# A change to a kernel

A Trainium2 kernel in raw Bass. Each change is traced through the code before it is run; then its result is given, and at the end why.

## The inputs

From the reference program:

~~~python
D_MODEL = 2048
BATCH = 1
SEQ = 256
DEPTH = 2
N_A_LAYERS = DEPTH // 2
N_B_LAYERS = DEPTH - N_A_LAYERS
SSM_WIDTH = D_MODEL // 2
SSM_GROUP = 16
SSM_GROUPS = SSM_WIDTH // SSM_GROUP
SSM_STATE = 64
DT_MIN = 0.001
DT_MAX = 0.1
N_HEADS = 16
HEAD_DIM = 128
N_KV_HEADS = 4
HEADS_PER_KV = N_HEADS // N_KV_HEADS
ATTN_WIDTH = N_HEADS * HEAD_DIM
KV_WIDTH = N_KV_HEADS * HEAD_DIM
N_BRANCH = 3
CMP_BLOCK = 32
CMP_STRIDE = 16
SEL_BLOCK = 64
N_SELECT = 16
WINDOW = 512
Q_BLOCK = 64
B_IN_WIDTH = ATTN_WIDTH * (1 + N_BRANCH) + N_BRANCH * N_HEADS
LN_EPS = 1e-5
DEEPNORM_ALPHA = (2 * DEPTH) ** 0.25
DEEPNORM_BETA = (8 * DEPTH) ** -0.25
MASK_VALUE = -1e30
FORCE_SCORE = 1e6
DEPTH_2 = 1
DIFF_WIDTH = D_MODEL // 2
SB_WIDTH = D_MODEL - DIFF_WIDTH
DIFF_QK_DIM = 64
DIFF_V_DIM = 2 * DIFF_QK_DIM
DIFF_HEADS = DIFF_WIDTH // DIFF_V_DIM
SB_HEAD_DIM = 128
SB_HEADS = SB_WIDTH // SB_HEAD_DIM
D_FF = 4 * D_MODEL
ROPE_THETA = 500000.0
ROPE_FRACTION_DEN = 4
BLOCK_Q = 128
def setup_inputs(seed=0):
    out = dict(first_inputs(seed))
    for name, value in second_inputs(seed + 1).items():
        if name != "x":
            out[name + "_2"] = value
    return out
def setup_inputs(seed=0):
    import zlib
    import numpy as np
    out = dict(_drawn_inputs(seed))
    spreads = {}
    factors = {'a_lam_re': 64.0,
     'a_b_re': 3.596,
     'a_b_im': 3.661,
     'a_c_re': 3.674,
     'a_c_im': 3.496,
     'a_b_glu': 38.178,
     'cmp_pos_k': 61.542,
     'cmp_pos_v': 8.0,
     'lambda_q1_2': 8.0,
     'lambda_k1_2': 8.0}
    for name, (base, spread) in spreads.items():
        noise = np.random.default_rng([zlib.crc32(name.encode()), seed]).standard_normal(out[name].shape)
        drawn = base * np.exp(spread * noise) if base else spread * noise
        out[name] = jnp.asarray(drawn.astype(out[name].dtype))
    for name, factor in factors.items():
        out[name] = (out[name] * factor).astype(out[name].dtype)
    return out
~~~

## The kernel

This version passes the check below. Parts that the changes do not touch are left out, as marked.

~~~python
import math
import numpy as np
import concourse.bass as bass
from concourse import mybir
F32 = mybir.dt.float32
F32R = mybir.dt.float32r
ALU = mybir.AluOpType
ACT = mybir.ActivationFunctionType
AX_X = mybir.AxisListType.X
P = 128
TOK = 256
NT = TOK // P
DM = 2048
KT = DM // P
COLS = 512
SLOTS = 8
# ... lines 17 to 19 left out
CB = SSM_W // P
NST = 32
PH, NB = 4, TOK // 4
QST = NST // 4
# ... lines 24 to 40 left out
U_AIN, U_GLU, U_AOUT, U_KV, U_NSA = 0, 4, 5, 7, 14
# ... lines 42 to 55 left out
        self.eng, self.sem, self.base, self.n = eng, sem, 0, 0
# ... lines 57 to 60 left out
    def wait(self, value=None):
# ... lines 62 to 73 left out
def constants():
# ... lines 75 to 104 left out
    put("steps", np.broadcast_to(PH * np.concatenate([np.arange(8), 8 * np.arange(8)]).astype(np.float32), (P, 16)))
    return c
def build(nc, ins, out):
# ... lines 108 to 113 left out
    def sem(name):
        return ctx.enter_context(nc.semaphore(name))
    K1 = 1024
    RAW = at("raw", [P, SLOTS, 2, COLS], F32, base)
# ... lines 118 to 157 left out
    UT = ssm("u_cols", [P, CB, PH, NB])
# ... lines 159 to 164 left out
    KD = ssm("tap_blocks", [P, 2, 3, P])
    DG = ssm("skip_diagonals", [P, 2, P])
    SP = ssm("ssm_params", [P, 16, NST])
# ... lines 168 to 171 left out
    UP = [at(f"u_phases{i}", [P, QST, NB], F32, placed["y_cols"] + (4 + 2 * i) * K1) for i in range(2)]
    BBC = at("b_powers_compact", [P, 2, QST, PH, 16], F32, placed["z_cols"] + 4 * K1)
# ... lines 174 to 176 left out
    CX = [at(f"c_powers{i}", [P, PH, 2, QST, 2, 16], F32, base + (96 + 8 * i) * K1) for i in range(2)]
# ... lines 178 to 183 left out
    BB = core("b_powers", [P, 2, QST, PH, 2, 16])
# ... lines 185 to 220 left out
    DQ = att("diff_q_cols", [P, 4, TOK])
    DK = att("diff_k_cols", [P, 4, TOK])
    DV = att("diff_v_rows", [P, NT, COLS])
    SQ = att("sb_q_cols", [P, 4, TOK])
    SK = att("sb_k_cols", [P, 4, TOK])
    SV = att("sb_v_rows", [P, NT, COLS])
# ... lines 227 to 239 left out
    LSM = at("lambda_small", [P, 8], F32, base + 207 * K1)
    mlp = region(157 * K1, END)
    SUM = mlp("hidden_sums", [P, 2, COLS])
    HID = mlp("hidden_tmp", [P, 2, COLS])
    GF = mlp("last_gain", [P, DM])
    ACC = [ctx.enter_context(nc.psum_tensor(f"acc{i}", [P, NT, COLS], F32)) for i in range(2)]
    BANKS = [ctx.enter_context(nc.psum_tensor(f"banks{i}", [P, 2, COLS], F32)) for i in range(2)]
    BK = [BANKS[i // 2][:, i % 2, :] for i in range(4)]
    PAIRS = ACC + BANKS
    raw_in = [sem(f"raw_in{i}") for i in range(SLOTS)]
    hi_ready = sem("hi_ready")
    lo_ready = sem("lo_ready")
    slot_used = sem("slot_used")
    acc_free = sem("acc_free")
    act_part = sem("act_part")
    h_ready = sem("h_ready")
    tr_full = sem("tr_full")
    tr_tmp = sem("tr_tmp")
    split_done = sem("split_done")
    x_loaded = sem("x_loaded")
    const_in, params_in, ssm_in = sem("const_in"), sem("params_in"), sem("ssm_in")
    const_rest, xh_ready = sem("const_rest"), sem("xh_ready")
    x_first = [sem(f"x_first{i}") for i in range(4)]
    bc_in, kvp_in, gain_in = sem("bc_in"), sem("kvp_in"), sem("gain_in")
    dve_steps, pool_steps = sem("dve_steps"), sem("pool_steps")
    params_full, params_done = sem("params_full"), sem("params_done")
    rows_ready = sem("rows_ready")
    tile_full, tile_rows = sem("tile_full"), sem("tile_rows")
    out_ready = sem("out_ready")
    stored = sem("stored")
    rows_set = sem("rows_set")
    tab_dve, tab_act = sem("tab_dve"), sem("tab_act")
    zeroed = sem("zeroed")
    glu_bias = sem("glu_bias")
    ring_full, ring_read = sem("ring_full"), sem("ring_read")
    bb_ready, cx_first, cx_ready = sem("bb_ready"), sem("cx_first"), sem("cx_ready")
# ... lines 276 to 281 stand in the diff
    gw_in = sem("gw_in")
    s_full, nm_ready, p_ready = sem("s_full"), sem("nm_ready"), sem("p_ready")
    t_full, pt_ready, o_full, o_read = sem("t_full"), sem("pt_ready"), sem("o_full"), sem("o_read")
    z_tanh, z_used = sem("z_tanh"), sem("z_used")
    rot_raw, rot_full = sem("rot_raw"), sem("rot_full")
    a_full, b_full, c_full = sem("a_full"), sem("b_full"), sem("c_full")
    a_dve, a_act, w_dve = sem("a_dve"), sem("a_act"), sem("w_dve")
    b_act, ss_act, ms_dve, r_pool, on_dve = sem("b_act"), sem("ss_act"), sem("ms_dve"), sem("r_pool"), sem("on_dve")
    sb_full, sb_summed = sem("sb_full"), sem("sb_summed")
    f_dve, f_pool = sem("f_dve"), sem("f_pool")
    sb_abs, sb_act = sem("sb_abs"), sem("sb_act")
    x_rows = sem("x_rows")
    row_squares = sem("row_squares")
    ms_rows, rstd_rows = sem("ms_rows"), sem("rstd_rows")
    lam_in, hn_in = sem("lam_in"), sem("hn_in")
    ln_cols_in, ln_cols = sem("ln_cols_in"), sem("ln_cols")
    root_diag, root_cols, root_tables = sem("root_diag"), sem("root_cols"), sem("root_tables")
    lam_dve, lam_act = sem("lam_dve"), sem("lam_act")
    gelu_done, hid_dve, hid_high, hid_part = sem("gelu_done"), sem("hid_dve"), sem("hid_high"), sem("hid_part")
    natural_done = sem("natural_done")
    last_rows, last_gained, last_scaled = sem("last_rows"), sem("last_gained"), sem("last_scaled")
    def rows_cols(w, row0, col0):
        return w[bass.ds(row0, 2 * P), bass.ds(col0, COLS)].rearrange("(k p) n -> p k n", p=P)
    A_IN, A_GLU, A_OUT, KV_W = ins["a_w_in"][0], ins["a_w_glu"][0], ins["a_w_out"][0], ins["kv_w"]
    B_IN, B_OUT = ins["b_w_in"][0], ins["b_w_out"][0]
    QKV_W, OUT_W, M_IN, M_OUT = ins["w_in_2"][0], ins["w_out_2"][0], ins["w_mlp_in_2"][0], ins["w_mlp_out_2"][0]
    KV_COL = [0, 1, 2, None, 3, 4, 5]
# ... lines 309 to 322 stand in the diff
        def slot(unit, s, src, view=None):
            if isinstance(unit, int) and unit == U_AIN + 1:
                sp.wait_ge(slot_used, s + 1)
            elif not isinstance(unit, int) or unit > 0:
                sp.wait_ge(lo_ready, unit * SLOTS - SLOTS + s + 1)
            dst = RAW[:, s, :, :] if view is None else view
            sp.dma_start(dst, src).then_inc(raw_in[s], 16)
        def unit_wide(unit, w, col0, row0=0):
            for s in range(SLOTS):
                slot(unit, s, rows_cols(w, row0 + 2 * P * s, col0))
        def unit_half(unit, w, col0):
            for s in range(SLOTS):
                slot(unit, s, rows_cols(w, 2 * P * (s % 4), col0 + COLS * (s // 4)))
        x_in = ins["x"][0].rearrange("(t p) d -> p t d", p=P)
        sp.dma_start(CST[:, 0:CONST_FIRST], ins["consts"][:, 0:CONST_FIRST]).then_inc(const_in, 16)
        def x_piece(i):
            cols = slice(i * COLS, (i + 1) * COLS)
            sp.dma_start(X[:, :, cols], x_in[:, :, cols]).then_inc(x_first[i], 16)
        x_piece(0)
        for s in range(SLOTS):
            slot(U_AIN, s, rows_cols(A_IN, 2 * P * s, 0))
            if s in (1, 3, 4):
                x_piece(1 + (1, 3, 4).index(s))
        for i, name in enumerate(("a_b_re", "a_b_im")):
            sp.dma_start(BN[:, i, :, :], ins[name][0].rearrange("(s w) p c -> (w p) s c", w=2)).then_inc(bc_in, 16)
# ... lines 348 to 355 stand in the diff
        sp.wait_ge(slot_used, SLOTS * (U_GLU + 1))
        sp.dma_start(X[:, :, :], x_in).then_inc(x_loaded, 16)
        unit_half(U_AOUT + 1, A_OUT, 2 * COLS)
        for u, c in enumerate(KV_COL):
            if c is not None:
                unit_wide(U_KV + u, KV_W, COLS * c)
                continue
            for s in range(SLOTS):
                w1 = ins["cmp_w1_k" if s < 4 else "cmp_w1_v"]
                src = w1[bass.ds(1024 * (s % 4), 1024), :].rearrange("(i d) e -> d i e", d=HD)
                slot(U_KV + u, s, src, RAW[:, s, :, :].rearrange("p k (i e) -> p (k i) e", e=HD))
        unit_wide(U_NSA, B_IN, 0)
        with sp.Fori(0, 3) as g:
            for j in range(3):
                unit_wide(g * 4 + (U_NSA + 1 + j), B_IN, g * COLS + ZW * (1 + j))
            unit_wide(g * 4 + (U_NSA + 4), B_IN, g * COLS + COLS)
        for j in range(3):
            unit_wide(U_NSA + 13 + j, B_IN, 3 * COLS + ZW * (1 + j))
        for u in range(4):
            unit_wide(U_BOUT + u, B_OUT, COLS * u)
        for n in range(12):
            half, kind = divmod(n, 6)
            unit_wide(U_QKV + n, QKV_W, 1024 * kind + COLS * half)
        for n, (c, k) in enumerate(OUT_ORDER):
            slot(U_WOUT + n // SLOTS, n % SLOTS, rows_cols(OUT_W, 2 * P * k, COLS * c))
        with sp.Fori(0, 4) as q:
            for j in range(4):
                unit_wide(q * 8 + (U_MLP + j), M_IN, q * 2048 + COLS * j)
            for j in range(4):
                unit_wide(q * 8 + (U_MLP + 4 + j), M_OUT, COLS * j, q * 2048)
        for t in range(NT):
            sp.wait_ge(out_ready, t + 1)
            sp.dma_start(out[0, t * P:(t + 1) * P, DM // 2:DM], X[:, t, DM // 2:DM]).then_inc(stored, 16)
        sp.wait_ge(stored, 16 * 2 * NT)
    TR_X, TR_X1, TR_Y, TR_H, TR_MIX, TR_H2 = 0, 8, 16, 24, 32, 48
    @block.tensor
    def _(pe):
# ... lines 393 to 409 left out
        def gemm(unit, group, mode, xh=XH, xl=XL, ready=None, extras=None, s0=0, s1=SLOTS, kt0=0, parity=None):
            g2 = group if parity is None else parity
            if group >= 2:
                pe.wait_ge(acc_free, group - 1)
# ... lines 414 to 466 left out
                kt = 2 * s + j
                for m in range(4):
                    ins_ = nc.tensor.matmul(ACC[0][:, m // 2, (m % 2) * TOK:(m % 2 + 1) * TOK], RAW[:, s, j, m * P:(m + 1) * P],
                                            XF[kt // 8][:, kt % 8, :], start=kt == 0 and m % 2 == 0, stop=kt == KT - 1,
                                            skip_group_check=True)
            ins_.then_inc(slot_used, 1)
        pe.wait_ge(const_in, 16)
        x_turn(0)
        def params_turn(n):
            if n == 0:
                pe.wait_ge(rows_set, 1)
            else:
                pe.wait_ge(params_in, 16 * PARAM_DMAS)
            nc.tensor.transpose(ACC[1][:, n, 0:P], PR[:, 1 - n, :], ID).then_inc(params_full, 1)
        def ring(f):
            if f >= 3:
                pe.wait_ge(ring_read, f - 2)
            return BK[f % 3]
        def c_turn(n):
            bank = ring(C_FILL + n)
            if n == 0:
                pe.wait_ge(bc_in, 64)
                pe.wait_ge(params_done, 2)
                pe.wait_ge(tr_tmp, TR_X + 8)
            for ri in range(2):
                for cb in range(4):
                    for w in range(2):
                        pick = ID.rearrange("p (s w c) -> p s w c", w=2, c=16)[:, :, w, :]
                        o = bank[64 * w:64 * w + 64, (4 * ri + cb) * 64:(4 * ri + cb + 1) * 64].rearrange("p (s c) -> p s c", c=16)
                        ins_ = nc.tensor.matmul(o, CN[:, ri, 4 * n + cb, :], pick, start=True, stop=True)
            ins_.then_inc(ring_full, 1)
        def b_turn(q):
            pe.wait_ge(bb_spread, q + 1)
            for n in range(4):
                bank = ring(b_fill(q, n))
                for j in range(4):
# ... lines 503 to 520 stand in the diff
                    ins_ = nc.tensor.matmul(bank[:, st * NB:(st + 1) * NB], BT[:, st, ri, :], UP[q % 2][:, st, :],
                                            start=True, stop=True)
                ins_.then_inc(ring_full, 1)
        def taps(q):
            pe.wait_ge(cx_first, q + 1)
            pe.wait_ge(cx_spread, q + 1)
            bank = ring(tap_fill(q))
            for cb in range(2):
                for s4 in range(4):
                    st = 4 * cb + s4
                    for ri in range(2):
                        cols = BB[:, ri, st, 0, :, :].rearrange("p w c -> p (w c)")
                        o = bank[32 * s4:32 * s4 + 32, 96 * cb:96 * cb + 96].rearrange("p (d c) -> p d c", d=3)
                        ins_ = nc.tensor.matmul(o, cols, CX[q % 2][:, 0:3, ri, st, :, :].rearrange("p d w c -> p d (w c)"),
                                                start=ri == 0, stop=ri == 1)
            ins_.then_inc(ring_full, 1)
            pe.wait_ge(diag_ready, q + 1)
            if q:
                pe.wait_ge(gelu_done, q)
            y_ = BK[3].rearrange("p (b t) -> p b t", b=2)
            for cb in range(2):
                nc.tensor.matmul(y_[:, cb, :], DG[:, cb, :], UT[:, 2 * q + cb, :, :].rearrange("p i n -> p (i n)"),
                                 start=cb == 0, stop=False, skip_group_check=True)
            pe.wait_ge(ring_read, tap_fill(q) + 1)
            for cb in range(2):
                for d in range(3):
                    ins_ = nc.tensor.matmul(y_[:, cb, d * NB:3 * NB], KD[:, cb, d, :],
                                            UT[:, 2 * q + cb, 0:3 - d, :].rearrange("p i n -> p (i n)"),
                                            start=False, stop=False, skip_group_check=True)
            ins_.then_inc(taps_done, 1)
        def y(q):
            pe.wait_ge(hs_ready, q + 1)
            y_ = BK[3].rearrange("p (b t) -> p b t", b=2)
            for cb in range(2):
                for i in range(PH):
                    for ri in range(2):
                        for s4 in range(4):
                            st = 4 * cb + s4
                            late = i < PH - 1
                            ins_ = nc.tensor.matmul(y_[32 * s4:32 * s4 + 32, cb, i * NB + late:(i + 1) * NB],
                                                    CX[q % 2][:, i + 1 if late else 0, ri, st, :, :].rearrange("p w c -> p (w c)"),
                                                    H[:, ri, st, 0:NB - late], start=False, stop=ri == 1, skip_group_check=True)
            ins_.then_inc(y_full, 1)
        def beside(tau):
            if tau == 0:
                x_turn(1)
                params_turn(1)
            if tau == 2:
                x_turn(2)
            if tau == 3:
                x_turn(3)
            if tau == 7:
                c_turn(0)
# ... lines 574 to 587 stand in the diff
                y(0)
            if tau == 18:
# ... lines 590 to 596 stand in the diff
                y(1)
            if tau == 24:
# ... lines 599 to 605 stand in the diff
                y(2)
            if tau == 30:
                taps(3)
        params_turn(0)
        for s in range(SLOTS):
            whole_tick(s)
            beside(s)
        pe.wait_ge(split_done, TR_X + 8)
        for au in range(1, 4):
            gemm(U_AIN + au, G_AIN + au, "cols", extras=lambda s, au=au: beside(SLOTS * au + s))
        for n, (c, k) in enumerate(GLU_ORDER):
            if k == 0:
                pe.wait_ge(acc_free, G_GLU + c - 1)
            pe.wait_ge(h_ready, k + 1)
            tick(SLOTS * U_GLU + n, n, "cols", (G_GLU + c) % 2, 2 * k, k == 0, k == 3, HH, GL)
            if n == 2:
                y(3)
        for c in range(3):
            gemm(U_AOUT + c // 2, G_AOUT + c, "rows", HH, HL, s0=4 * (c % 2), s1=4 * (c % 2) + 4, kt0=CB,
                 ready=lambda s, c=c: pe.wait_ge(h_ready, 4 + s + 1) if c == 0 else None)
        pe.wait_ge(acc_free, G_AOUT + 2)
        tiles_apart(U_AOUT + 1, (G_AOUT + 3) % 2, CB, True, HH, HL)
        for b in range(4):
            tile_turn(TR_X1, 0, b)
        for b in range(2):
            tile_turn(TR_X1, 1, b)
        def later_turns(s):
            if s in (1, 3):
                tile_turn(TR_X1, 1, 2 + s // 2)
        gemm(U_KV, G_KV, "cols", ready=tiles_ready(TR_X1), extras=later_turns)
        gemm(U_KV + 1, G_KV + 1, "cols")
        gemm(U_KV + 2, G_KV + 2, "cols")
        pe.wait_ge(comp_dve, 2)
        for kv_ in range(2):
            for s4 in range(4):
                s = 4 * kv_ + s4
                pe.wait_ge(lo_ready, (U_KV + 3) * SLOTS + s + 1)
                for i8 in range(8):
                    i = 8 * s4 + i8
# ... lines 645 to 685 left out
        def group(g, more):
            def scores(n):
                if n == 0:
                    pe.wait_ge(acc_free, g * 4 + (G_NSA + 1))
# ... lines 690 to 693 left out
                bank = BK[n % 2]
                if n < 2:
                    for h in range(4):
                        ins_ = nc.tensor.matmul(bank[:, h * 16:(h + 1) * 16], QT[:, h, n * P:(n + 1) * P],
                                                KC[:, :, g:g + 1].rearrange("p n o -> p (n o)"), start=True, stop=True)
                else:
                    h, keys = (n - 2) % 4, KS if n < 6 else KW
                    for t in range(NT):
                        lo, w = (0, P) if t == 0 else (P, TOK)
                        nc.tensor.matmul(bank[:, lo:lo + w], QT[:, h, t * P:(t + 1) * P],
                                         keys[:, g:g + 1, 0:w].rearrange("p o k -> p (o k)"), start=True, stop=False)
                        d = lo + w - P
                        ins_ = nc.tensor.matmul(bank[:, d:d + P], ID_R[:, :], CAUSAL_R[:, :], start=False, stop=True)
# ... lines 707 to 752 left out
        pe.wait_ge(acc_free, G_BOUT + 2)
# ... lines 754 to 765 left out
        def rotate(n):
            pair = [G_QKV, G_QKV + 1, G_QKV + 6, G_QKV + 7][n] % 2
            dst = (DQ, DK)[n % 2]
            for b in range(2):
                pe.wait_ge(rot_raw, 2 * n + b + 1)
                ins_ = nc.tensor.matmul(ACC[pair][:, b, :], const("rotate"),
                                        dst[:, 2 * b:2 * b + 2, :].rearrange("p m t -> p (m t)"), start=True, stop=True)
                ins_.then_inc(rot_full, 1)
        def diff_scores(n):
            h = n % 4
            if h == 0:
                pe.wait_ge(acc_free, G_QKV + 6 * (n // 4) + 3)
# ... lines 778 to 808 left out
        def head_turn(order, turned):
            pe.wait_ge(on_dve, order + 1)
            bank = BK[3] if order % 8 < 4 else BK[2]
# ... lines 812 to 814 left out
            for t in range(NT):
                ins_ = nc.tensor.transpose(bank[:, t * P:(t + 1) * P], ON[:, order % 2, t, :], ID)
            ins_.then_inc(tr_full, 1)
        def sb_scores(n):
            h = n % 4
            if h == 0:
                pe.wait_ge(acc_free, G_QKV + 6 * (n // 4) + 6)
# ... lines 822 to 871 left out
        def residual_turns(chunk):
            pe.wait_ge(acc_free, G_WOUT + chunk + 1)
# ... lines 874 to 883 left out
        for n, (c, k) in enumerate(OUT_ORDER):
            if k == 0:
                pe.wait_ge(acc_free, G_WOUT + c - 1)
# ... lines 887 to 895 left out
        def wide(unit, free, pairs, ready=None, extras=None):
            for s in range(SLOTS):
# ... lines 898 to 901 left out
                for m in range(4):
                    if s == 0 and m % 2 == 0:
                        pe.wait_ge(acc_free, free[m // 2])
# ... lines 905 to 914 left out
        def quarter(q, first, last):
# ... lines 916 to 920 left out
            for j in range(4):
                pe.wait_ge(acc_free, g0 + (3 if j < 2 else 4))
# ... lines 923 to 933 left out
    def _(act):
        seen = [SLOTS]
        def high(base_, n=1):
            for _ in range(n):
# ... lines 938 to 944 left out
                nc.scalar.activation(WH[:, s % SPLIT, :, :], RAW[:, s, :, :], ACT.Copy).then_inc(hi_ready, SLOTS + 1 if first_one else 1)
# ... lines 946 to 963 left out
        for dst, src in rows:
            act.dma_start(dst, src).then_inc(ssm_in, 16)
        def params_copy(n, i):
            act.wait_ge(params_full, n)
            nc.scalar.activation(PT[:, i, :], ACC[1][:, n - 1, 0:P], ACT.Copy).then_inc(params_done, 1)
        def x_cols(i0, i1):
            for i in range(i0, i1):
                act.wait_ge(tr_full, TR_X + i + 1)
                for j in range(2):
                    kt = 2 * i + j
                    ins_ = nc.scalar.activation(XF[kt // 8][:, kt % 8, :].rearrange("p (i n) -> p i n", i=PH),
                                                phases(BK[i % 4][:, j * TOK:(j + 1) * TOK]), ACT.Copy)
                ins_.then_inc(tr_tmp, 1)
        def rounded(i0, i1):
            for i in range(i0, i1):
                act.wait_ge(tr_tmp, TR_X + i + 1)
                nc.scalar.activation(XH[:, 2 * i:2 * i + 2, :], XF[i // 4][:, 2 * i % 8:2 * i % 8 + 2, :], ACT.Copy).then_inc(xh_ready, 1)
        x_cols(0, 2)
        def filled(f):
            act.wait_ge(ring_full, f + 1)
            return BK[f % 3]
        def c_copy(n):
            bank = filled(C_FILL + n)
            for ri in range(2):
                ins_ = nc.scalar.activation(CC[:, ri, 16 * n:16 * n + 16, :].rearrange("p s c -> p (s c)"),
                                            bank[:, 256 * ri:256 * ri + 256], ACT.Copy, scale=-1.0 if ri else 1.0)
            ins_.then_inc(ring_read, 1)
        def c_spread(q):
            act.wait_ge(ring_read, C_FILL + q // 2 + 1)
            if q < 2:
                act.wait_ge(zeroed, 5)
            else:
                act.wait_ge(y_full, q - 1)
            for w in range(2):
                h = slice(64 * w, 64 * w + 64)
                ins_ = nc.scalar.activation(CX[q % 2][h, 0, :, :, w, :], CC[h, :, 8 * q:8 * q + 8, :], ACT.Copy)
            ins_.then_inc(cx_first, 1)
        def b_spread(q):
            act.wait_ge(bb_ready, q + 1)
            if q:
                act.wait_ge(ring_full, tap_fill(q - 1) + 1)
            else:
                act.wait_ge(zeroed, 1)
            for w in range(2):
                h = slice(64 * w, 64 * w + 64)
                ins_ = nc.scalar.activation(BB[h, :, :, :, w, :].rearrange("p r s k c -> p (r s k) c"),
                                            BBC[h, :, :, :, :].rearrange("p r s k c -> p (r s k) c"), ACT.Copy)
            ins_.then_inc(bb_spread, 1)
        def c_powers_spread(q):
            act.wait_ge(cx_ready, q + 1)
            for w in range(2):
                h = slice(64 * w, 64 * w + 64)
                ins_ = nc.scalar.activation(CX[q % 2][h, 1:4, :, :, w, :].rearrange("p k r s c -> p (k r s) c"),
                                            CXC[h, :, :, :, :].rearrange("p k r s c -> p (k r s) c"), ACT.Copy)
            ins_.then_inc(cx_spread, 1)
        def b_copy(q):
            for n in range(4):
                bank = filled(b_fill(q, n))
# ... lines 1022 to 1030 stand in the diff
            for ri in range(2):
                bank = filled(bu_fill(q, ri))
                nc.scalar.activation(BU[:, ri, :, :].rearrange("p s n -> p (s n)"), bank[:, :], ACT.Copy).then_inc(ring_read, 1)
        def taps_copy(q):
            bank = filled(tap_fill(q))
            if q:
                act.wait_ge(taps_done, q)
            else:
                act.wait_ge(zeroed, 2)
            for s4 in range(4):
                h = slice(32 * s4, 32 * s4 + 32)
                dst = KD.rearrange("p b d c -> p (b d) c")[h, :, 32 * s4:32 * s4 + 32]
                ins_ = nc.scalar.activation(dst, bank[h, 0:192].rearrange("p (a c) -> p a c", c=32), ACT.Copy)
            ins_.then_inc(ring_read, 1)
        def diagonals(q):
            if q:
                act.wait_ge(taps_done, q)
            for cb in range(2):
                ins_ = nc.scalar.activation(DG[:, cb, :], ID, ACT.Copy, scale=PT[:, 0, 64 + 2 * q + cb:65 + 2 * q + cb])
            ins_.then_inc(diag_ready, 1)
        def decay(q):
            if q >= 2:
                act.wait_ge(scanned, q - 1)
            nc.scalar.activation(DECAY[:, q % 2, :, 1:NB], SP[:, 6, 8 * q:8 * q + 8].unsqueeze(2).to_broadcast([P, QST, NB - 1]),
                                 ACT.Copy).then_inc(decay_ready, 1)
        def u_copy(au):
            done(SLOTS * (au + 1))
            if au == 0:
                act.wait_ge(split_done, TR_X + 8)
            for b in range(2):
                ins_ = nc.scalar.activation(UT[:, 4 * au + 2 * b:4 * au + 2 * b + 2, :, :].rearrange("p m i n -> p (m i n)"),
                                            ACC[au][:, b, :], ACT.Copy)
            ins_.then_inc(acc_free, 1)
        def z_epilogue(zu):
            for b in range(2):
                if b == 0:
# ... lines 1067 to 1072 left out
        def beside(tau):
            if tau == 0:
                params_copy(1, 1)
                act.wait_ge(params_done, 1)
                nc.scalar.activation(SP[:, 0, :], PT[:, 1, 64:96], ACT.Exp).then_inc(tab_act, 1)
                x_cols(2, 4)
                params_copy(2, 0)
                rounded(0, 2)
            if tau == 1:
                act.wait_ge(tab_dve, 1)
                nc.scalar.activation(SP[:, 1, :], SP[:, 3, :], ACT.Exp)
                nc.scalar.activation(SP[:, 6, :], SP[:, 3, :], ACT.Exp, scale=float(PH)).then_inc(tab_act, 1)
            if tau == 2:
                act.wait_ge(tab_dve, 2)
                nc.scalar.activation(SP[:, 4:6, :], SP[:, 4:6, :], ACT.Sin, scale=SINK).then_inc(tab_act, 1)
                rounded(2, 4)
                x_cols(4, 6)
            if tau == 3:
                x_cols(6, 8)
                rounded(4, 6)
            if tau == 4:
                rounded(6, 8)
            if tau == 6:
                act.wait_ge(params_done, 2)
                diagonals(0)
                act.wait_ge(zeroed, 3)
                act.wait_ge(tab_act, 2)
                decay(0)
                decay(1)
            if tau == 5:
                act.wait_ge(tab_dve, 3)
                nc.scalar.activation(BASE[:, :, :, :], BASE[:, :, :, :], ACT.Sin, scale=SINK).then_inc(tab_act, 1)
            if tau == 7:
                c_copy(0)
                c_copy(1)
                c_spread(0)
                c_spread(1)
            if tau == 8:
                u_copy(0)
# ... lines 1112 to 1118 stand in the diff
            if tau == 11:
                taps_copy(0)
                diagonals(1)
            if tau == 14:
# ... lines 1123 to 1129 stand in the diff
            if tau == 17:
                c_powers_spread(1)
                gelu(0)
                c_spread(2)
                decay(2)
            if tau == 18:
                taps_copy(1)
                diagonals(2)
            if tau == 20:
# ... lines 1139 to 1145 stand in the diff
                c_powers_spread(2)
                gelu(1)
                c_spread(3)
                decay(3)
            if tau == 24:
                taps_copy(2)
                diagonals(3)
            if tau == 26:
# ... lines 1154 to 1160 stand in the diff
                c_powers_spread(3)
                gelu(2)
            if tau == 30:
                taps_copy(3)
                z_epilogue(0)
        for tau in range(4 * SLOTS):
            p = tau + LEAD
            if p >= seen[0]:
                high(0)
            beside(tau)
        z_epilogue(1)
        assert seen[0] == 4 * SLOTS + LEAD, seen[0]
        high(0, 2)
        gelu(3)
        high(0, 3)
        for c in range(2):
            if c:
                high(0, 2)
            done(SLOTS * U_GLU + (6, 8)[c])
            for m in range(4):
                bias = PT[:, 0, 72 + 4 * c + m:73 + 4 * c + m]
                if c == 0 and m == 0:
                    act.wait_ge(glu_bias, 1)
                nc.scalar.activation(ACC[c][:, m // 2, (m % 2) * TOK:(m % 2 + 1) * TOK], ACC[c][:, m // 2, (m % 2) * TOK:(m % 2 + 1) * TOK],
                                     ACT.Tanh, scale=0.5, bias=bias).then_inc(act_part, 1)
        high(0)
        unit()
        unit()
        def tile_turned(first, m, row, gain, bias):
            t, b = TURN_ORDER[m]
            act.wait_ge(tr_full, first + 4 * t + b + 1)
            if m >= 2:
                act.wait_ge(split_done, first + m - 1)
            for j in range(4):
                kt = 4 * b + j
                ins_ = nc.scalar.activation(TMP[:, m % 2, :, :].rearrange("p j t -> p (j t)")[:, j * P:(j + 1) * P],
# ... lines 1197 to 1203 left out
        def half_copy(unit_, group, dst, scale=1.0):
            done(SLOTS * (unit_ + 1))
            nc.scalar.activation(dst, ACC[group % 2][:, 0, :], ACT.Copy, scale=scale).then_inc(act_part, 1)
        def flat(x):
            return x.rearrange("p m t -> p (m t)")
        def kvc_high(n):
            done(SLOTS * (U_KV + n + 1))
            for b in range(2):
                nc.scalar.activation(KVC[:, n, :, 0, 2 * b:2 * b + 2].rearrange("p t h -> p h t"),
                                     ACC[(G_KV + n) % 2][:, b, :].rearrange("p (h t) -> p h t", h=2), ACT.Copy).then_inc(act_part, 1)
# ... lines 1214 to 1227 left out
        def rows_copy(g):
            for i in range(2):
# ... lines 1230 to 1232 left out
                nc.scalar.activation(TMP[:, i, :, :], BK[i].rearrange("p (j t) -> p j t", j=2)[:, :, :], ACT.Copy).then_inc(tr_tmp, 1)
        def group(g, more, base_):
# ... lines 1235 to 1246 left out
            def turned_probs(n):
# ... lines 1248 to 1250 left out
                if n < 2:
                    nc.scalar.activation(PTC[0:16, n, :], BK[2][0:16, :], ACT.Copy).then_inc(pt_ready, 1)
                else:
                    nc.scalar.activation(PTB[:, n % 2, :], BK[2][:, 0:384], ACT.Copy).then_inc(pt_ready, 1)
# ... lines 1255 to 1274 left out
        def q_epilogue(g):
            act.wait_ge(slot_used, g * 32 + SLOTS * (U_NSA + 5))
            nc.scalar.activation(flat(QT[:, 0:2, :]), ACC[0][:, 0, :], ACT.Copy, scale=HD ** -0.5).then_inc(act_part, 1)
        done(SLOTS * (U_NSA + 1))
        nc.scalar.activation(flat(QT[:, 0:2, :]), ACC[0][:, 0, :], ACT.Copy, scale=HD ** -0.5).then_inc(act_part, 1)
# ... lines 1280 to 1302 left out
        def raw_epilogue(n):
            unit_ = U_QKV + [0, 1, 6, 7][n]
            dst = (DQ, DK)[n % 2]
# ... lines 1306 to 1308 left out
            for b in range(2):
                nc.scalar.activation(flat(dst[:, 2 * b:2 * b + 2, :]), ACC[n % 2][:, b, :], ACT.Copy,
                                     scale=64 ** -0.5 if n % 2 == 0 else 1.0).then_inc(rot_raw, 1)
        def qkv_epilogue(n):
# ... lines 1313 to 1318 left out
            dst = {2: DV[:, 0, :], 5: SV[:, 0, :]}[kind]
# ... lines 1320 to 1323 left out
            half_copy(U_QKV + n, G_QKV + n, dst, RSTD[:, 0:1])
# ... lines 1325 to 1335 left out
        def second_stage(kind, j, i):
            for h in range(4):
                n = 4 * j + h
                order = 8 * j + (0 if kind == "diff" else 4) + h
                if kind == "diff":
                    if i == 4 * h:
                        for m in range(2):
                            dst = (P1, P2)[m]
# ... lines 1344 to 1346 left out
                            for t in range(NT):
                                lo, w = (0, P) if t == 0 else (P, TOK)
                                ins_ = nc.scalar.activation(dst[:, n % 2, lo:lo + w], BK[m][:, lo:lo + w], ACT.Exp,
# ... lines 1350 to 1352 left out
                    if i == 4 * h + 1:
# ... lines 1354 to 1356 left out
                        nc.scalar.activation(PT2[:, n % 2, :], BK[2][:, 0:384], ACT.Copy).then_inc(b_act, 1)
# ... lines 1358 to 1393 left out
        def gained(chunk):
            for i in (2 * chunk, 2 * chunk + 1):
                act.wait_ge(tr_full, TR_H2 + i + 1)
                for j in range(2):
                    kt = 2 * i + j
                    ins_ = nc.scalar.activation(XH[:, kt, :], BK[i % 4][:, j * TOK:(j + 1) * TOK], ACT.Copy,
# ... lines 1400 to 1406 left out
        for ticks, chunks in ((8, (0, 1)), (8, (2,)), (4, ())):
# ... lines 1408 to 1410 left out
            for c in chunks:
                act.wait_ge(acc_free, G_WOUT + c + 1)
# ... lines 1413 to 1415 left out
        def hidden(q, j):
            act.wait_ge(slot_used, q * 64 + SLOTS * (U_MLP + j + 1))
            for b in range(2):
                if j:
                    act.wait_ge(hid_dve, q * 8 + (2 * j - 1 + b))
                nc.scalar.activation(SUM[:, b, :].rearrange("p (m t) -> p m t", m=2), halves(j, b)[:, :, 1, :], ACT.Copy).then_inc(hid_part, 1)
            for b in range(2):
                act.wait_ge(hid_dve, q * 8 + (2 * j + b + 1))
                kt = 4 * j + 2 * b
                nc.scalar.activation(flat(HH[:, kt:kt + 2, :]), HID[:, b, :], ACT.Copy).then_inc(hid_high, 1)
        def quarter(q, base_, last, extras=None):
            for j in range(8):
# ... lines 1428 to 1430 left out
                if last and j >= 5:
                    act.wait_ge(acc_free, G_MLP + 24 + j)
# ... lines 1433 to 1441 left out
        def last_tile(t):
# ... lines 1443 to 1446 left out
            nc.scalar.activation(X[:, t, 0:DM // 2], X[:, t, 0:DM // 2], ACT.Copy, scale=RSTD[:, t:t + 1]).then_inc(last_scaled, 1)
# ... lines 1448 to 1452 left out
    def _(v):
# ... lines 1454 to 1560 left out
        def b_powers(q, ri):
            st = slice(8 * q, 8 * q + 8)
            wide = [P, PH, QST, 16]
            if ri == 0:
# ... lines 1565 to 1568 left out
            f = [COEF[:, :, i, st].unsqueeze(3).to_broadcast(wide) for i in range(2)]
            b = [BN[:, i, st, :].unsqueeze(1).to_broadcast(wide) for i in range(2)]
            m = [T2[:, i, :].rearrange("p (k s c) -> p k s c", k=PH, c=16) for i in range(2)]
            steps.inc(V.tensor_tensor(m[0], f[0], b[ri], ALU.mult))
            TT(m[1], f[1], b[1 - ri], ALU.mult)
            ins_ = V.tensor_tensor(BBC[:, ri, :, :, :].rearrange("p s k c -> p k s c"), m[0], m[1], ALU.add if ri else ALU.subtract)
            if ri:
# ... lines 1576 to 1579 left out
        def c_powers(q, ri):
            st = slice(8 * q, 8 * q + 8)
            wide = [P, 3, QST, 16]
            if ri == 0:
                v.wait_ge(ring_read, C_FILL + q // 2 + 1)
                if q:
                    v.wait_ge(cx_spread, q)
            a = [AK[:, 1:4, i, st].unsqueeze(3).to_broadcast(wide) for i in range(2)]
            c = [CC[:, i, st, :].unsqueeze(1).to_broadcast(wide) for i in range(2)]
            m = [T2[:, i, 0:384].rearrange("p (k s c) -> p k s c", k=3, c=16) for i in range(2)]
            steps.inc(V.tensor_tensor(m[0], a[0], c[ri], ALU.mult))
            TT(m[1], a[1], c[1 - ri], ALU.mult)
            ins_ = V.tensor_tensor(CXC[:, :, ri, :, :], m[0], m[1], ALU.subtract if ri else ALU.add)
            if ri:
# ... lines 1594 to 1597 left out
        def rotations(q, i):
            wide = [P, QST, 8, 8]
            st = slice(8 * q, 8 * q + 8)
            if q == 0 and i == 0:
                v.wait_ge(tab_act, 4)
            coarse = [BASE[:, j, st, 8:16].unsqueeze(3).to_broadcast(wide) for j in range(2)]
            fine = [BASE[:, j, st, 0:8].unsqueeze(2).to_broadcast(wide) for j in range(2)]
# ... lines 1605 to 1613 left out
        def turn_inputs(q, i):
            if i == 0:
                v.wait_ge(ring_read, bu_fill(q, 1) + 1)
# ... lines 1617 to 1624 left out
        def scan(q):
            v.wait_ge(decay_ready, q + 1)
            for ri in range(2):
                ins_ = V.tensor_tensor_scan(T2[:, ri, :], DECAY[:, q % 2, :, :].rearrange("p s n -> p (s n)"), T1[:, ri, :],
                                            0.0, ALU.mult, ALU.add)
                if ri:
# ... lines 1631 to 1656 left out
        def z_epilogue(zu):
            for b in range(2):
# ... lines 1659 to 1661 left out
                if b:
                    ins_.then_inc(acc_free, 1)
# ... lines 1664 to 1741 left out
        for c in range(2):
            for b in range(2):
# ... lines 1744 to 1748 left out
                if b:
                    ins_.then_inc(acc_free, 1)
                    v.wait_ge(acc_free, G_GLU + c + 1)
# ... lines 1752 to 1759 left out
                src = YT[:, 4 * c + 2 * b:4 * c + 2 * b + 2, :].rearrange("p k (i n) -> p k i n", i=PH)
                hi_, lo_ = (x[:, kt:kt + 2, :].rearrange("p k (n i) -> p k i n", i=PH) for x in (HH, HL))
                split(hi_, lo_, src, h_ready)
        def residual(unit_done, pair, chunk, alpha=None):
            v.wait_ge(slot_used, unit_done)
            for t in range(NT):
# ... lines 1766 to 1772 left out
                if t:
                    ins_.then_inc(acc_free, 1)
                else:
                    steps.inc(ins_)
        def chunk_stats(chunk, group):
            v.wait_ge(acc_free, group + 1)
            for t in range(NT):
                steps.inc(V.bn_stats(STATS[:, t, chunk, :], X[:, t, chunk * COLS:(chunk + 1) * COLS]))
        def tile_residual(t, chunk, group, alpha):
            xr = X[:, t, chunk * COLS:(chunk + 1) * COLS]
            ins_ = V.scalar_tensor_tensor(xr, xr, alpha, ACC[group % 2][:, t, :], ALU.mult, ALU.add)
            if t:
                ins_.then_inc(acc_free, 1)
                v.wait_ge(acc_free, group + 1)
# ... lines 1787 to 1830 left out
        def half_copy(unit_, group, dst, scale=1.0):
            part()
            v.wait_ge(slot_used, SLOTS * (unit_ + 1))
            ins_ = V.tensor_scalar(dst, ACC[group % 2][:, 1, :], scale, None, ALU.mult, ALU.bypass)
            ins_.then_inc(acc_free, 1)
        def kvc_low(n):
            for b in range(2):
# ... lines 1838 to 1840 left out
                if b:
                    ins_.then_inc(acc_free, 1)
# ... lines 1843 to 1846 left out
        def positions():
            kvc_low(1)
            v.wait_ge(acc_free, G_KV + 2)
# ... lines 1850 to 1897 left out
        def group(g, more, base_):
# ... lines 1899 to 1937 left out
            def z_epilogue(j):
                v.wait_ge(o_read, g * 10 + (2, 6, 10)[j])
                for t in range(NT):
# ... lines 1941 to 1943 left out
                    if t:
                        ins_.then_inc(acc_free, 1)
                        v.wait_ge(acc_free, g * 4 + (G_NSA + 2 + j))
# ... lines 1947 to 1974 left out
        def q_epilogue(g, share):
            v.wait_ge(act_part, share)
            v.wait_ge(slot_used, g * 32 + SLOTS * (U_NSA + 5))
            V.tensor_scalar(flat(QT[:, 2:4, :]), ACC[0][:, 1, :], HD ** -0.5, None, ALU.mult, ALU.bypass).then_inc(acc_free, 1)
# ... lines 1979 to 2037 left out
        def rotary(n):
            group = [G_QKV, G_QKV + 1, G_QKV + 6, G_QKV + 7][n]
            dst = (DQ, DK)[n % 2]
            for b in range(2):
                v.wait_ge(rot_full, 2 * n + b + 1)
                d = dst[:, 2 * b:2 * b + 2, :]
# ... lines 2044 to 2049 left out
                if b:
                    ins_.then_inc(acc_free, 1)
                else:
                    steps.link(ins_)
        def qkv_epilogue(n):
# ... lines 2055 to 2063 left out
            for b in range(2):
                dst = (SQ if kind == 3 else SK)[:, 2 * b:2 * b + 2, :]
                ins_ = V.scalar_tensor_tensor(dst, ACC[(G_QKV + n) % 2][:, b, :].rearrange("p (m t) -> p m t", m=2),
                                              HD ** -0.5 if kind == 3 else 1.0, RR[:, :].unsqueeze(1).to_broadcast([P, 2, TOK]),
                                              ALU.mult, ALU.mult)
                if b:
                    ins_.then_inc(acc_free, 1)
# ... lines 2071 to 2204 left out
        def hidden(q, j):
            for b in range(2):
# ... lines 2207 to 2210 left out
                if b:
                    ins_.then_inc(acc_free, 1)
                else:
                    steps.inc(ins_)
            for b in range(2):
                if b:
                    v.wait_ge(acc_free, q * 8 + (G_MLP + j + 1))
# ... lines 2218 to 2276 left out
    def _(pool):
# ... lines 2278 to 2287 left out
        for dst, src in rows:
            pool.dma_start(dst, src).then_inc(params_in, 16)
# ... lines 2290 to 2300 left out
        def gains(dst, name, layer, cols):
            src = ins[name][layer] if layer is not None else ins[name]
            return dst, src[cols].partition_broadcast(P)
# ... lines 2304 to 2390 left out
~~~

## The check

Each version is built for the chip and then run in the instruction-level simulator with its race detector on. The run must end, and the outputs must be finite and agree with the reference within bounds. A version can fail by a data race, a semaphore race, a deadlock, NaN or inf, wrong values, a read of memory that it has not written, or a refusal by the build. The simulator fills memory that was never written with NaN and refuses most reads of bytes that still belong to an earlier tile. The race detector takes semaphore waits and drains, with what follows from them, as order. Queue order serves between TensorE's matmuls and transposes, except in the row-tile case below; on another engine it does not order a compute instruction's write after an earlier compute instruction's read, whatever the distance. It also counts as data races, when nothing orders them, two engines on one PSUM bank and 32-partition quadrant, reads included; two matmuls from different row tiles of one tiling mode into one bank and quadrant; and two Pool instructions in which different Q7 cores both read or both write the same 16 partitions, the cores being counted from each operand's start partition. A wait on an engine's compute instruction covers its earlier compute instructions. Most reads of SBUF or PSUM bytes last written under another tensor's name are refused, padding included.

## Change 1, to the kernel above

~~~diff
--- before.py
+++ after.py
@@ -276,6 +276,7 @@
     bb_spread, cx_spread = sem("bb_spread"), sem("cx_spread")
     diag_ready, decay_ready = sem("diag_ready"), sem("decay_ready")
     inputs_read, scanned = sem("inputs_read"), sem("scanned")
+    u_in = sem("u_in")
     hs_ready, taps_done, y_full = sem("hs_ready"), sem("taps_done"), sem("y_full")
     comp_full, comp_act, comp_dve = sem("comp_full"), sem("comp_act"), sem("comp_dve")
     gate_split, gate_full, gate_tanh = sem("gate_split"), sem("gate_full"), sem("gate_tanh")
@@ -309,14 +310,16 @@
     C_FILL, Q_FILL = 0, 2
     def phases(x):
         return x.rearrange("p (n i) -> p i n", i=PH)
+    def q_fill(q):
+        return Q_FILL + 7 * q + min(q, 1)
     def b_fill(q, n):
-        return Q_FILL + 8 * q + n
-    def u_fill(q):
-        return Q_FILL + 8 * q + 4
+        return q_fill(q) + n
+    def u_fill():
+        return Q_FILL + 4
     def bu_fill(q, ri):
-        return Q_FILL + 8 * q + 5 + ri
+        return q_fill(q + 1) - 3 + ri
     def tap_fill(q):
-        return Q_FILL + 8 * q + 7
+        return q_fill(q + 1) - 1
     block = ctx.enter_context(nc.Block())
     @block.sync
     def _(sp):
@@ -348,8 +351,24 @@
         for i, name in enumerate(("a_c_re", "a_c_im")):
             sp.dma_start(CN[:, i, :, :], ins[name][0].rearrange("(k r) c p -> (r c) k p", r=8)).then_inc(bc_in, 16)
         sp.dma_start(CST[:, CONST_FIRST:], ins["consts"][:, CONST_FIRST:]).then_inc(const_rest, 16)
+        def u_phases(q):
+            sp.wait_ge(acc_free, q // 2 + 1)
+            if q >= 2:
+                sp.wait_ge(ring_full, bu_fill(q - 2, 1) + 1)
+            else:
+                sp.wait_ge(ring_read, C_FILL + 2)
+            for k in range(PH):
+                for s4 in range(4):
+                    dst = UP[q % 2].rearrange("p (b s) n -> p b s n", b=2)[32 * k:32 * k + 32, :, s4, :]
+                    sp.dma_start(dst, UT[32 * s4:32 * s4 + 32, 2 * q:2 * q + 2, PH - 1 - k, :]).then_inc(u_in, 16)
         for u in range(1, 4):
-            unit_wide(U_AIN + u, A_IN, COLS * u)
+            for s in range(SLOTS):
+                slot(U_AIN + u, s, rows_cols(A_IN, 2 * P * s, COLS * u))
+                if s == 3 and u == 2:
+                    u_phases(1)
+                if s == 3 and u == 3:
+                    u_phases(2)
+                    u_phases(3)
         for n, (c, k) in enumerate(GLU_ORDER):
             slot(U_GLU, n, rows_cols(A_GLU, 2 * P * k, COLS * c))
         unit_half(U_AOUT, A_OUT, 0)
@@ -503,18 +522,21 @@
                     rows = BB[:, j % 2, 2 * n + j // 2, :, :, :].rearrange("p k w c -> p (k w c)")
                     ins_ = nc.tensor.transpose(bank[:, j * P:(j + 1) * P], rows, ID)
                 ins_.then_inc(ring_full, 1)
-        def u_turn(q):
-            bank = ring(u_fill(q))
-            if q % 2 == 0:
-                pe.wait_ge(acc_free, q // 2 + 1)
+        def u_turn():
+            bank = ring(u_fill())
+            pe.wait_ge(acc_free, 1)
             for st in range(QST):
                 s4 = st % 4
                 for k in range(PH):
                     ins_ = nc.tensor.matmul(bank[32 * k:32 * k + 32, st * NB:(st + 1) * NB], ID[:, 32 * s4:32 * s4 + 32],
-                                            UT[:, 2 * q + st // 4, PH - 1 - k, :], start=True, stop=True)
+                                            UT[:, st // 4, PH - 1 - k, :], start=True, stop=True)
             ins_.then_inc(ring_full, 1)
         def bu(q):
-            pe.wait_ge(ring_read, u_fill(q) + 1)
+            if q:
+                pe.wait_ge(ring_read, b_fill(q, 3) + 1)
+                pe.wait_ge(u_in, 256 * q)
+            else:
+                pe.wait_ge(ring_read, u_fill() + 1)
             for ri in range(2):
                 bank = ring(bu_fill(q, ri))
                 for st in range(QST):
@@ -574,14 +596,13 @@
                 c_turn(1)
             if tau == 9:
                 b_turn(0)
-                u_turn(0)
+                u_turn()
             if tau == 10:
                 bu(0)
             if tau == 11:
                 taps(0)
             if tau == 15:
                 b_turn(1)
-                u_turn(1)
             if tau == 16:
                 bu(1)
             if tau == 17:
@@ -590,7 +611,6 @@
                 taps(1)
             if tau == 21:
                 b_turn(2)
-                u_turn(2)
             if tau == 22:
                 bu(2)
             if tau == 23:
@@ -599,7 +619,6 @@
                 taps(2)
             if tau == 27:
                 b_turn(3)
-                u_turn(3)
             if tau == 28:
                 bu(3)
             if tau == 29:
@@ -1022,9 +1041,9 @@
                 if q and n == 0:
                     act.wait_ge(ring_full, bu_fill(q - 1, 1) + 1)
                 nc.scalar.activation(BT[:, 2 * n:2 * n + 2, :, :].rearrange("p s r n -> p (s r n)"), bank[:, :], ACT.Copy).then_inc(ring_read, 1)
-        def u_turned(q):
-            bank = filled(u_fill(q))
-            nc.scalar.activation(UP[q % 2][:, :, :].rearrange("p s n -> p (s n)"), bank[:, :], ACT.Copy).then_inc(ring_read, 1)
+        def u_turned():
+            bank = filled(u_fill())
+            nc.scalar.activation(UP[0][:, :, :].rearrange("p s n -> p (s n)"), bank[:, :], ACT.Copy).then_inc(ring_read, 1)
         def bu_copy(q):
             if q:
                 act.wait_ge(inputs_read, q)
@@ -1112,7 +1131,7 @@
                 b_spread(0)
             if tau == 9:
                 b_copy(0)
-                u_turned(0)
+                u_turned()
             if tau == 10:
                 c_powers_spread(0)
                 bu_copy(0)
@@ -1123,7 +1142,6 @@
                 b_spread(1)
             if tau == 15:
                 b_copy(1)
-                u_turned(1)
             if tau == 16:
                 u_copy(1)
                 bu_copy(1)
@@ -1139,7 +1157,6 @@
                 b_spread(2)
             if tau == 21:
                 b_copy(2)
-                u_turned(2)
             if tau == 22:
                 bu_copy(2)
             if tau == 23:
@@ -1154,7 +1171,6 @@
                 b_spread(3)
             if tau == 27:
                 b_copy(3)
-                u_turned(3)
             if tau == 28:
                 bu_copy(3)
             if tau == 29:
~~~

### Trace

1. The diff, hunk by hunk.
   - A new semaphore `u_in`.
   - Ring numbering: `q_fill(q) = Q_FILL + 7*q + min(q, 1)`. `u_fill()` takes no argument, and `bu_fill` and `tap_fill` count back from `q_fill(q+1)`.
   - Sync queue: `u_phases(q)`, 16 SBUF to SBUF DMAs from `UT` into `UP[q % 2]`, each adding 16 to `u_in`. It is called for q = 1 in unit 2 after s = 3, and for q = 2, 3 in unit 3 after s = 3.
   - Tensor queue: `u_turn` serves q = 0 only. `bu(q)` for q > 0 waits for `ring_read` and `u_in >= 256 * q`.
   - `beside` on the tensor queue: `u_turn(1..3)` removed.
   - Scalar queue: `u_turned` serves q = 0 only, writing `UP[0]`; calls for q = 1..3 removed.

2. Do the fill numbers match the order of fills? C fills are 0, 1.
   - q = 0: `q_fill` 2, b 2..5, u 6, bu `10-3+ri` = 7, 8, tap 9.
   - q = 1: `q_fill` 10, b 10..13, bu 14, 15, tap 16.
   - q = 2: b 17..20, bu 21, 22, tap 23.
   - q = 3: b 24..27, bu 28, 29, tap 30.

   The tensor queue makes b, (u), bu, tap in that order, and the scalar queue copies them in that order. `pe.wait_ge(ring_read, f - 2)` with bank `f % 3` frees the bank of fill f-3. Numbering closes.

3. Does the removed block take a needed wait with it? `u_turn(q)` held `acc_free >= q // 2 + 1`, which also ordered the tensor reads of `UT` after `u_copy`. `taps(2)` reads `UT[:, 4:6]`. Before it, `bu(2)` waits `u_in >= 512`; DMAs for q = 2 are issued after `sp.wait_ge(acc_free, 2)`. `u_copy(1)` also precedes the scalar queue's later ring increments (its `acc_free` at tau 16, `ring_read` of `bu_copy(1)` after it). `bu(2)` and `taps(2)` require `ring_read` past 16, and a wait on an engine's compute instruction covers its earlier compute instructions. `taps(1)` reads `UT[:, 2:4]`, from `u_copy(0)` at tau 8, before ring reads 3 and up. Closes.

4. Are shapes and contents of the DMA right? The old matmul put `UT[32*s4 + m, 2q + st//4, 3-k, n]` at partition `32k + m`, column block `st`. The destination `"p (b s) n -> p b s n", b=2` with QST = 8 gives s = 4 and st = 4b + s4, shape [32, 2, 64]. The source `UT[32*s4:32*s4+32, 2*q:2*q+2, PH-1-k, :]` is [32, 2, 64] as well. Partitions come from dim 0 on both sides, as the Trainium skill's SBUF page demands. Sixteen DMAs (4 k by 4 s4) cover 128 partitions by 8 blocks. The mapping is the same as the old one. The helper `ssm` that sets the dtype of `UT` is left out.

5. Is `UP` free when it is overwritten?
   - q = 1, `UP[1]`: `ring_read >= 2`, so both c turns are over. What else lay there before stands in left-out lines.
   - q = 2, `UP[0]`: `ring_full >= bu_fill(0, 1) + 1` = 9, raised by the last matmul of `bu(0)`, its only reader.
   - q = 3, `UP[1]`: `ring_full >= bu_fill(1, 1) + 1` = 16, raised by the end of `bu(1)`.

   The write-after-read side closes.

6. Can the sync queue hang? At `u_phases(1)` it has issued ticks up to 19, and it needs `acc_free` 1 (tau 8) and `ring_read` 2 (tau 7). The scalar queue at tau 8 needs raw tick 8 + LEAD; LEAD's definition is left out, but up to 11 it fits. At `u_phases(2)` and `(3)` ticks up to 27 are issued, and the gates are `acc_free` 2 and `ring_full` 16, both at tau 16. `bu(1)` at tau 16 needs only `u_in` 256, issued earlier. No cycle shows.

7. What does `u_in` mean at each wait? The increments are 256 from q = 1, 256 from q = 2 and 256 from q = 3.
   - `bu(3)` waits for 768, the whole total. That wait is exact.
   - `bu(2)` at tau 22 waits for 512. Can q = 3's DMAs be in flight by then? The sync queue runs `u_phases(2)` and then `u_phases(3)` with no wait on `u_in`. The gates of q = 3 are `acc_free >= 2` and `ring_full >= 16`. Fill 15 is `bu(1)` at tau 16, six ticks before the `bu(2)` wait. Nothing in q = 3's path descends from the tensor queue's 512 wait. So all 32 DMAs of q = 2 and q = 3 may be in flight together, and 512 can be reached with, say, 240 from q = 2 and 16 from q = 3.

8. Could queue order rescue it? The Trainium skill's DMA page says completion is not FIFO per issuing engine, and that a wait on a semaphore shared by DMAs in flight can pass on the later one's engine completions before the earlier has landed. Is an intermediate gate hidden between them? Between the two calls stands nothing, and within `u_phases(3)` the gates are those two waits. `ring_full >= 16` is already a product of `bu(1)`, so it orders q = 3 after the 256 wait only. The suspicion holds: the 512 wait can be met by different increments.

9. The 256 wait in `bu(1)`: q = 2's DMAs need `acc_free >= 2` (from `u_copy(1)`, which waits `done(16)`), `ring_full >= 9`, and the slot of tick 27, `lo_ready >= 20`. None of these requires that the tensor queue has passed `u_in >= 256` in beside(16), unless the split depth, whose value is left out, makes `lo_ready` 20 depend on `slot_used` 18 or later. Even slot 17's matmuls come after beside(16), so a shallow split would order it. This one is open; the 512 wait does not depend on it.

10. Consequence in data: when the 512 wait passes on mixed increments, `bu(2)` reads `UP[0]` with a q = 2 piece possibly unlanded. That is the same fault seen at the buffer; the ambiguous semaphore value is its root and is met at the wait, before the read. In simulated time q = 2's data most likely lands long before tau 22, so values would be right and there would be no hang.

11. Weighing. Ring numbering, data mapping, buffer reuse and progress all hold on the printed lines. The certain fault is `pe.wait_ge(u_in, 256 * q)` at q = 2 with q = 3's increments unordered against it; the q = 1 wait may share it. The forecast is a semaphore race on `u_in`, with a data race on `UP[0]` as the second reading of the same gap.

Verdict before the run: it fails with a semaphore race (chance of passing: 7 in 100).

### Result

The version failed with a semaphore race.

~~~text
SemaphoreRace: SP (I-234) increments semaphore 155:u_in from 256 to 272 and is not ordered after PE (I-2161)'s wait for it >= 256, which can be met by SP (I-200) (incremented it to 16), SP (I-201) (incremented it to 32), SP (I-202) (incremented it to 48), SP (I-203) (incremented it to 64), SP (I-204) (incremented it to 80), SP (I-205) (incremented it to 96), SP (I-206) (incremented it to 112), SP (I-207) (incremented it to 128), SP (I-208) (incremented it to 144), SP (I-209) (incremented it to 160), SP (I-210) (incremented it to 176), SP (I-211) (incremented it to 192), SP (I-212) (incremented it to 208), SP (I-213) (incremented it to 224), SP (I-214) (incremented it to 240), SP (I-215) (incremented it to 256) and also by SP (I-201) (incremented it to 32), SP (I-202) (incremented it to 48), SP (I-203) (incremented it to 64), SP (I-204) (incremented it to 80), SP (I-205) (incremented it t
~~~

## Trying a fix

Steps 7 and 9 found it: I-234, q = 2's first increment (256 to 272), is unordered against PE I-2161's 256 wait for I-200 to I-215. The message is cut. Parity semaphores separate both pairs; for q = 3, ring_full >= 16 follows bu(1)'s wait.

~~~diff
--- before.py
+++ after.py
@@ -277,5 +277,5 @@
     diag_ready, decay_ready = sem("diag_ready"), sem("decay_ready")
     inputs_read, scanned = sem("inputs_read"), sem("scanned")
-    u_in = sem("u_in")
+    u_in = [sem(f"u_in{i}") for i in range(2)]
     hs_ready, taps_done, y_full = sem("hs_ready"), sem("taps_done"), sem("y_full")
     comp_full, comp_act, comp_dve = sem("comp_full"), sem("comp_act"), sem("comp_dve")
@@ -361,5 +361,5 @@
                 for s4 in range(4):
                     dst = UP[q % 2].rearrange("p (b s) n -> p b s n", b=2)[32 * k:32 * k + 32, :, s4, :]
-                    sp.dma_start(dst, UT[32 * s4:32 * s4 + 32, 2 * q:2 * q + 2, PH - 1 - k, :]).then_inc(u_in, 16)
+                    sp.dma_start(dst, UT[32 * s4:32 * s4 + 32, 2 * q:2 * q + 2, PH - 1 - k, :]).then_inc(u_in[q % 2], 16)
         for u in range(1, 4):
             for s in range(SLOTS):
@@ -535,5 +535,5 @@
             if q:
                 pe.wait_ge(ring_read, b_fill(q, 3) + 1)
-                pe.wait_ge(u_in, 256 * q)
+                pe.wait_ge(u_in[q % 2], 256 * ((q + 1) // 2))
             else:
                 pe.wait_ge(ring_read, u_fill() + 1)
~~~

The waits become 256 on u_in[1], 256 on u_in[0] and 512 on u_in[1]. Each is the whole total issued so far on its semaphore, and q = 3's increments follow the 256 wait through ring_full >= 16. One more semaphore is needed. The remaining risk is an earlier tenant of the UP[1] bytes, placed or read in left-out lines and hidden by the first failure; a pass is still the likelier outcome. Chance of passing: 83 in 100.

The patched version passed the check.

The run confirms that one semaphore per `UP` buffer is enough in the simulator; the patched version was not run on a chip. It cures the fault without a new wait, so later groups may still be issued before the tensor queue's wait for an earlier one. "Steps 7 and 9 found it" is too strong for the 256 wait, since step 9 says "This one is open". The risk over `UP[1]` rested on left-out lines, and the check found nothing there.

## Why change 1 failed

A wait for an intermediate count of DMA increments, as on `u_in`, is safe only if each increment it did not count is ordered after the wait or after the increments it counted. That is settled from the tools' source. Before the change, `UP` was filled by one scalar-queue activation per group, counted on `ring_read` in program order, so no later group could stand in for an earlier one.

A chip is exposed too: the Trainium skill's DMA page says that completion is not FIFO per issuing engine and that two DMAs in flight on one semaphore can satisfy a wait before the first has landed. That is plainest for the 512 wait, since no wait on `u_in` stands between `u_phases(2)` and `u_phases(3)`. `bu` would then read stale `UP` bytes, though the timing gap probably makes this rare (not run).

The trace in hindsight. Steps 7 and 8 decided it, through the 512 wait with `u_phases(3)` unordered against it. The message reports the sibling wait for 256, which step 9 left open; the result settles that `u_phases(2)` is unordered against it. Step 11 ranked the 512 wait as certain and the 256 wait as possible, yet the 256 wait was reported first. Steps 4, 5, 6 and 9 leaned on left-out lines (dtype of `UT`, earlier users of `UP[1]`, LEAD, split depth); the patched version, which keeps those lines, closes the first three as far as the check goes. The `UP[0]` read that step 11 ranked second has the same root, and the patched version shows no race there.

To carry over. When copies move to DMAs that count on one semaphore over several rounds, check for each intermediate threshold that the next round's first DMA on that semaphore is issued only after that wait, or after the increments it counts have landed; otherwise rounds that can be in flight together need separate semaphores, a wait for their whole total, or a wait that holds back the next round.
